# A change to a kernel

A Trainium2 kernel in raw Bass. Each change is traced through the code before it is run; then its result is given, and at the end why.

## The inputs

From the reference program:

~~~python
D_MODEL = 2048
BATCH = 1
SEQ = 128
DEPTH = 1
DEC_BATCH = 1
DEC_SEQ = 128
PAST_LEN = 128
GRID_W = 64
NORM_EPS = 1e-6
M_HEADS = 4
M_QK = 128
M_V = 256
M_CHUNK = 64
M_QK_W = M_HEADS * M_QK
M_V_W = M_HEADS * M_V
M_GATES = 4 * M_HEADS
A_HEADS = 16
A_KV = 4
A_GROUP = A_HEADS // A_KV
A_HD = 64
A_Q_W = A_HEADS * A_HD
A_KV_W = A_KV * A_HD
WINDOW = 128
ROPE_THETA = 10000.0
D_FF = 5632
N_MOD = 9
IN_SIZES = (M_QK_W, M_QK_W, M_V_W, M_V_W, M_GATES, A_Q_W, A_KV_W, A_KV_W, D_MODEL, D_MODEL)
IN_COLS = 2 * M_QK_W + 2 * M_V_W + M_GATES + A_Q_W + 2 * A_KV_W + 2 * D_MODEL
kernel_name = 'hybrid_mlstm_swa_flow_step'
~~~

The reference program's inputs, by name, type and shape:

~~~text
x_prompt: float32 [1, 128, 2048]
x_sample: float32 [1, 128, 2048]
cache_attn_k: float32 [1, 1, 128, 4, 64]
cache_attn_v: float32 [1, 1, 128, 4, 64]
state_mlstm_C: float32 [1, 1, 2, 4, 256, 128]
state_mlstm_n: float32 [1, 1, 2, 4, 128]
state_mlstm_m: float32 [1, 1, 2, 4]
c: float32 [1, 2048]
c_ctx: float32 [2048]
ada_w: float32 [1, 2048, 18432]
ada_b: float32 [1, 18432]
norm_ffn1_w: float32 [1, 2048]
ffn1_wi: float32 [1, 2048, 11264]
ffn1_wo: float32 [1, 5632, 2048]
norm_mix_w: float32 [1, 2048]
w_in: float32 [1, 2048, 8720]
mlstm_gate_b: float32 [1, 16]
mlstm_norm_w: float32 [1, 1024]
attn_q_norm_w: float32 [1, 64]
attn_k_norm_w: float32 [1, 64]
attn_sink: float32 [1, 16]
w_proj_m: float32 [1, 1024, 2048]
w_proj_a: float32 [1, 1024, 2048]
w_out: float32 [1, 2048, 2048]
norm_ffn2_w: float32 [1, 2048]
ffn2_wi: float32 [1, 2048, 11264]
ffn2_wo: float32 [1, 5632, 2048]
~~~

## The kernel

This version passes the check below. Parts that the changes do not touch are left out, as marked.

~~~python
from contextlib import ExitStack
import numpy as np
import concourse.bass as bass
from concourse import mybir
F32 = mybir.dt.float32
F32R = mybir.dt.float32r
ALU = mybir.AluOpType
ACT = mybir.ActivationFunctionType
AX = mybir.AxisListType
P = 128
D = 2048
KD = D // P
GROUPS = 2
CTX, LAT = 0, 1
TOK = GROUPS * P
CH = 512
NCH = D // CH
D_FF = 5632
FCH = D_FF // CH
MH, MQK, MV = 4, 128, 256
AH, AKV, HD = 16, 4, 64
NMOD = 9
EPS = 1e-6
GRID_W = 64
NEG = -3.0e38
IN_GATES = 2 * MH * MQK + 2 * MH * MV
VW = MV + 1
ZQ, ZK, ZV = 0, MH * MQK, 2 * MH * MQK
ZO = ZV + MH * VW
ZAQ = ZO + MH * MV
ZAK = ZAQ + AH * HD
ZAV = ZAK + AKV * HD
ZW = ZAV + AKV * HD
ZCH = (ZW - MH) // CH
NG = 4 * MH
# ... lines 36 to 45 left out
Z_ORDER = (0, 1, 2, 3, 6, 7, 8, 4, 5)
RAW, SPL = 4, 4
SH1, SC1, G1, SH2, SC2, G2, SH3, SC3, G3 = range(NMOD)
ADA_PRE = 8
PRE_CHUNKS = [v * 4 + q for q in range(4) for v in (SC1, SH1)] + [4 * G1]
QT = 6
C_ID, C_TRI, C_MASK, C_COS, C_SIN, C_SEL, C_TWO = 0, 128, 384, 640, 704, 768, 800
# ... lines 53 to 76 left out
        self.eng, self.sem, self.n = eng, sem, 0
    def __call__(self, *instructions):
        for ins in instructions:
# ... lines 80 to 82 left out
def build(nc, I, O):
    ctx = ExitStack()
    with ctx:
        def sem(name):
            return ctx.enter_context(nc.semaphore(name))
        def sems(name, n):
            return [sem(f"{name}{i}") for i in range(n)]
        BASE = (nc.sbuf_base + 63) // 64 * 64
        top = [BASE]
        def place(name, shape, dt=F32, at=None):
            if at is not None:
                top[0] = at
            size = 4 * int(np.prod(shape[1:]))
            t = nc.alloc_sbuf_tensor_at(name, shape, dt, offset=top[0])
            top[0] += (size + 31) // 32 * 32
            assert top[0] <= 229344, (name, top[0])
            return t
        x = place("x", [P, GROUPS, D])
# ... lines 101 to 106 stand in the diff
        adacols = place("adacols", [P, NMOD * KD, GROUPS])
        ctile = place("ctile", [P, KD, 32])
        normw = place("normw", [P, 3, KD])
# ... lines 110 to 116 left out
        SLOT = top[0]
        acc = place("acc", [P, GROUPS, D])
# ... lines 119 to 121 left out
        hT_hi = place("hT_hi", [P, 4, TOK], F32R)
        hT_lo = place("hT_lo", [P, 4, TOK], F32R)
        xm = place("xm", [P, KD, TOK], at=AFTER_ACC)
        Z = place("Z", [P, GROUPS, ZW], at=SLOT)
        SCR = top[0]
# ... lines 127 to 133 stand in the diff
        AFTER_ROWS = top[0]
        wg_raw = place("wg_raw", [P, KD, NG])
        wg = place("wg", [P, KD, 2, NG], F32R)
        AFTER_WG = top[0]
        gT = place("gT", [2 * NG, TOK], at=AFTER_ROWS)
        top[0] = AFTER_WG
        gateb = place("gateb", [P, NG])
        END = top[0]
        cache_k = place("cache_k", [P, AKV * HD])
        cache_v = place("cache_v", [P, AKV * HD])
        MN = top[0]
        m_normw = place("m_normw", [P, MH * MV])
        head_tmp = place("head_tmp", [P, AH, HD], at=MN)
        qk_w = place("qk_w", [P, 2, HD])
# ... lines 148 to 163 left out
        stat = place("stat", [P, 3, 2 * (AH + AKV)])
# ... lines 165 to 176 left out
        k_dup = place("k_dup", [P, 3, AKV, 2, HD], at=SCR)
        kTz_ctx = place("kTz_ctx", [P, AKV, 2, P])
        prob = place("prob", [P, 2, CH])
        kTz_lat = place("kTz_lat", [P, AKV, 2, 2 * P], at=SCR + 16480)
# ... lines 181 to 187 stand in the diff
        sga0 = Z[:, LAT, 0:GROUPS * CH].rearrange("p (g c) -> p g c", g=GROUPS)
        mix = place("mix", [P, GROUPS, D], at=SLOT + 16384)
        n_new = place("n_new", [2, MH * P], at=SCR + 16480 + 8256)
        ps = nc.alloc_psum_tensor("ps", [P, 8, CH], F32)
        gate_dram = nc.dram_tensor("gate_dram", (3, KD, GROUPS, P), F32).ap()
        ident = cst[:, C_ID:C_ID + P]
# ... lines 194 to 203 left out
        bias_zeroed, xm_act, acol_ready = sem("bias_zeroed"), sem("xm_act"), sem("acol_ready")
# ... lines 205 to 208 left out
        silu_done, h_done, hT_ps, hT_hi_ready, hT_lo_ready, acc_done = (
# ... lines 210 to 215 left out
        z_copied, misc_landed, mnorm_landed = sem("z_copied"), sem("misc_landed"), sem("mnorm_landed")
# ... lines 217 to 228 left out
            sem("v_wk_ready"), sem("state_ps"), sem("state_copied"), sem("state_copied_act"))
        h_var, h_root, hm_ready = sem("h_var"), sem("h_root"), sem("hm_ready")
# ... lines 231 to 236 stand in the diff
        score_ps, neg_max_ready, prob_ready, probT_ps, probT_ready, pv_done, sink_exp, ha_ready = (
            sem("score_ps"), sem("neg_max_ready"), sem("prob_ready"), sem("probT_ps"), sem("probT_ready"),
            sem("pv_done"), sem("sink_exp"), sem("ha_ready"))
        hcT_ps, hcT_hi_ready, hcT_lo_ready = sem("hcT_ps"), sem("hcT_hi_ready"), sem("hcT_lo_ready")
        sgm_ready, sga_ready, gm_used, ga_used, mix_ready = (
            sem("sgm_ready"), sem("sga_ready"), sem("gm_used"), sem("ga_used"), sem("mix_ready"))
        mixT_ps, mixT_hi_ready, mixT_lo_ready = sem("mixT_ps"), sem("mixT_hi_ready"), sem("mixT_lo_ready")
        state_stored, kv_stored, sink_arg = sem("state_stored"), sem("kv_stored"), sem("sink_arg")
# ... lines 245 to 251 left out
        def _(sp):
            def ada_load(n, tiles=range(4)):
                c = PRE_CHUNKS[n]
                if 0 in tiles:
                    at_least(sp, ada_rows_done, n - 1)
                    src = I["ada_b"][0:1, c * CH:(c + 1) * CH].broadcast_to([GROUPS, CH])
                    sp.dma_start(ada_bias[0:GROUPS, n % 2, :], src).then_inc(bias_landed[n % 2], 16)
                for q in tiles:
                    w = I["ada_w"][0].rearrange("(q k p) n -> q p k n", k=4, p=P)[q]
                    at_least(sp, ada_used, 4 * n + q - 3)
                    sp.dma_start(ada_w_sb[:, q, :, :], w[:, :, c * CH:(c + 1) * CH]).then_inc(ada_landed[q], 16)
# ... lines 263 to 267 left out
            def ffn(f, t0):
# ... lines 269 to 273 left out
                def ffn_out(j, ts, tx):
                    src = wo[0].rearrange("(q k p) n -> p q k n", k=4, p=P)
# ... lines 276 to 333 left out
        def _(pool):
# ... lines 335 to 371 left out
            pool.dma_start(O["new_mlstm_m"][0, 0:1, 0, :], mt[P - 1:P, 0, 0:MH]).then_inc(state_stored, 16)
            pool.dma_start(O["new_mlstm_m"][0, 0:1, 1, :], mt[0:1, 1, 0:MH]).then_inc(state_stored, 16)
# ... lines 374 to 378 left out
            pool.dma_start(O["new_mlstm_n"][0, 0].rearrange("d h k -> d (h k)"), n_new[:]).then_inc(state_stored, 16)
            pool.wait_ge(h_squared, GROUPS * MH)
            pool.memset(kTz_ctx[:], 0.0).then_inc(kT_zeroed, 1)
            pool.wait_ge(state_stored, 80)
            pool.memset(kTz_lat[:], 0.0).then_inc(kT_zeroed, 1)
# ... lines 384 to 397 stand in the diff
                z = Z[:, LAT, ZAQ + h0 * HD:ZAQ + h1 * HD].rearrange("p (h d) -> p h d", d=HD)
                z4, t4 = (t.rearrange("p h (a x f) -> p h a x f", a=2, x=2) for t in (z, head_tmp[:, 0:n, :]))
                for half in range(2):
                    for xx in range(2):
                        chain(pool.tensor_tensor(t4[:, :, half, xx, :], z4[:, :, half, 1 - xx, :],
                                                 sin[:, half, xx, :].unsqueeze(1).to_broadcast([P, n, HD // 4]), ALU.mult))
                chain(pool.tensor_tensor(z, z, cst[:, C_COS:C_COS + HD].unsqueeze(1).to_broadcast([P, n, HD]), ALU.mult))
                ins = pool.tensor_tensor(z, z, head_tmp[:, 0:n, :], ALU.add)
# ... lines 406 to 418 stand in the diff
            pool.memset(ada_bias[:], 0.0).then_inc(bias_zeroed, 1)
            pool.wait_ge(units_done, U_OUT)
            pool.wait_ge(gate_stored, 32)
            gate_load(1)
            pool.wait_ge(gate_rows_ready, FCH + 1)
            gate_store(2, 0)
            pool.wait_ge(gate_stored, 48)
            pool.wait_ge(ada_used, 4 * NMOD * NCH)
            pool.wait_ge(x_updated, 2 * NCH)
            gate_load(2)
        @blk.tensor
        def _(pe):
# ... lines 431 to 448 left out
            def ada_T(c):
                pe.wait_ge(ada_blk_ready, c + 1)
                pe.transpose(ps[:, 7, P:2 * P], ada_rows_sb[:, 0:P], ident).then_inc(ada_T_done, 1)
            def norm(s):
                for g in range(GROUPS):
                    pe.wait_ge(diag_ready, 2 * s + g + 1)
                    for j in range(8):
                        if s == 1 and g == 0 and j in (1, 7):
                            pe.wait_ge(acc_done, 44 + j // 7)
                        if s == 2 and g == 0 and j == 3:
                            pe.wait_ge(y_read, 1)
                        if g == LAT:
# ... lines 461 to 475 left out
            def unit(us, ux, hi, lo, kb, banks, first, last, halves=(0, 1), groups=(CTX, LAT)):
                pe.wait_ge(lo_ready, us + ux + 1)
                slot = us % SPL
                for kk in halves:
                    for g in groups:
                        a_hi = hi[:, kb + kk, g * P:(g + 1) * P]
                        a_lo = lo[:, kb + kk, g * P:(g + 1) * P]
                        out = ps[:, banks + g, :]
                        pe.matmul(out, a_hi, w_hi[:, slot, kk, :], start=(first and kk == 0), stop=False)
                        pe.matmul(out, a_hi, w_lo[:, slot, kk, :], start=False, stop=False)
                        mm = pe.matmul(out, a_lo, w_hi[:, slot, kk, :], start=False, stop=(last and kk == 1))
                if 1 in halves and LAT in groups:
                    mm.then_inc(units_done, 1)
                return mm
# ... lines 490 to 516 left out
            def ffn(f, u0, stage):
                def ffn_in(i, us, ux, ada=None):
# ... lines 519 to 543 left out
                    if not first:
                        pe.wait_ge(silu_done, FCH * f + i)
                    x_chunk(us, ux, 0, g_between, stage if first else None)
                    if not first:
                        pe.wait_ge(h_done, FCH * f + i)
                        pe.wait_ge(acc_done, 45 * f + 4 * i - 3)
                    x_chunk(us + 8, ux, 2, u_between)
                def ffn_out(j, us, ux, epilogue=False, between=None):
# ... lines 552 to 558 stand in the diff
                            else:
                                pe.wait_ge(h_done, FCH * f + j + 2)
# ... lines 561 to 566 stand in the diff
                    if epilogue:
                        for g in range(GROUPS):
                            for n in range(2, NCH):
                                for k in range(2):
                                    mm = unit(us + 2 * n + k, ux, hT_hi, hT_lo, 2 * k, (0, 6)[n - 2], k == 0, k == 1, groups=(g,))
                                if g == CTX:
                                    mm.then_inc(ctx_done, 1)
                def h_transposes(i):
                    pe.wait_ge(h_done, FCH * f + i + 1)
                    if not isinstance(i, int) or i:
# ... lines 577 to 581 left out
                    mm.then_inc(hT_ps, 1)
# ... lines 583 to 818 left out
            def new_norm():
                pe.wait_ge(inter_added, 8)
                for hd in range(MH):
                    mm = pe.matmul(ps[0:2, 4, hd * P:(hd + 1) * P], wk[:, hd, :], Z[:, CTX, ZK + hd * MQK:ZK + (hd + 1) * MQK],
                                   start=True, stop=True)
# ... lines 824 to 840 stand in the diff
                for kv in range(AKV):
                    mm = pe.transpose(ps[:, (4, 5, 0)[n], kv * P:(kv + 1) * P],
                                      k_dup[:, n, kv, :, :].rearrange("p a d -> p (a d)"), ident)
# ... lines 844 to 879 left out
            def attention(i):
                if i < 12:
                    scores(i)
                if 1 <= i <= 12:
                    prob_transposes(i - 1)
                if i >= 2:
                    values(i - 2)
# ... lines 887 to 906 left out
            for b in range(64):
# ... lines 908 to 943 left out
                if b == 15:
# ... lines 945 to 970 stand in the diff
                pe.wait_ge(sga_ready, n)
                x_chunk(U_MERGE + 8, ux, 2)
                pe.wait_ge(gm_used, n)
                for k in range(4):
                    unit(U_MERGE + 16 + k, ux, hcT_hi, hcT_lo, 2 * k, 4, k == 0, k == 3)
                pe.wait_ge(mix_ready, n)
                for k in range(4):
# ... lines 978 to 985 stand in the diff
                for k in range(8 if n < NCH - 1 else 4):
# ... lines 987 to 997 left out
        def _(act):
            chain = Chain(act, act_chain)
# ... lines 1000 to 1008 left out
            def ada_load(c, par, tiles=range(4)):
                src = I["ada_b"][0:1, bass.ds(c * CH, CH)].broadcast_to([GROUPS, CH])
                if 0 in tiles:
                    at_least(act, ada_rows_done, c - 1)
                    act.dma_start(ada_bias[0:GROUPS, par, :], src).then_inc(bias_landed[par], 16)
                for q in tiles:
                    w = I["ada_w"][0].rearrange("(q k p) n -> q p k n", k=4, p=P)[q]
                    at_least(act, ada_used, 4 * c + q - 3)
                    act.dma_start(ada_w_sb[:, q, :, :], w[:, :, bass.ds(c * CH, CH)]).then_inc(ada_landed[q], 16)
# ... lines 1018 to 1030 left out
            def norm0_quarter(q):
# ... lines 1032 to 1038 left out
                for b in range(2):
                    for g in range(GROUPS):
                        k = 4 * q + 2 + b
                        ins = act.activation(xm[:, k, g * P:(g + 1) * P], xm[:, k, g * P:(g + 1) * P], ACT.Identity,
# ... lines 1043 to 1047 left out
            def norm(s, sh, u0):
                base = 4 + 8 * (s - 1)
                def modulate(j, g):
                    act.wait_ge(norm_ps, norm_done(s, g, j))
                    for b in range(2):
                        k = 2 * j + b
                        ins = act.activation(xm[:, k, g * P:(g + 1) * P], ps[:, j, b * TOK + g * P:b * TOK + (g + 1) * P],
# ... lines 1055 to 1080 left out
                hi(7, 8)
            def ffn(f, u0):
# ... lines 1083 to 1088 stand in the diff
                        if not isinstance(i, int) or k or i:
                            split(us + k + AHEAD, ux)
# ... lines 1091 to 1098 stand in the diff
                            ada_load(ada + 2, 0, range(2) if last else range(4))
                        if k == 7:
                            act.wait_ge(units_done, us + ux + 8)
                            if not first:
                                act.wait_ge(h_done, FCH * f + i)
# ... lines 1104 to 1132 left out
                else:
                    ffn_in(0, u0, 0, g3={0: 4 * G3, 8: 4 * G3 + 1})
                    step(1, 0, g3={0: 4 * G3 + 2, 8: 4 * G3 + 3})
                with act.Fori(2, FCH - 1) as i:
                    step(i, (i - 1) * 24)
# ... lines 1138 to 1144 stand in the diff
                    root_table()
                    for n in range(2):
# ... lines 1147 to 1163 left out
            for n, name in enumerate(("c_ctx", "c", "norm_ffn1_w", "norm_mix_w", "norm_ffn2_w")):
                src = I[name].rearrange("(k p) -> k p", p=P) if len(I[name].shape) == 1 else \
# ... lines 1166 to 1192 left out
            def evict(n):
                c, banks = Z_ORDER[n], (0, 2, 0, 2, 6, 6, 6, 4, 6)[n]
                act.wait_ge(units_done, U_IN + 8 * n + 8)
                src = ps[:, banks:banks + 2, :]
                if c in (2, 3):
                    o = ZV + 2 * (c - 2) * VW
                    dst = Z[:, :, o:o + 2 * VW].rearrange("p g (h v) -> p g h v", h=2)[:, :, :, 0:MV]
                    src = src.rearrange("p g (h v) -> p g h v", h=2)
# ... lines 1201 to 1222 left out
            def decays_of(i):
# ... lines 1224 to 1226 left out
                for hd in range(MH):
                    ins = act.activation(decays[:, i % 2, hd, :], ps[:, 4 + i % 2, hd * P:(hd + 1) * P], ACT.Exp,
# ... lines 1229 to 1236 left out
            def exps(i):
                act.wait_ge(neg_max_ready, i + 1)
                at_least(act, probT_ps, i - 1)
                heads, keys = (4, P) if i < 4 else (2, 2 * P)
                for c in range(heads):
                    col = 4 * i + c if i < 4 else AH + 2 * (i - 4) + c
                    ins = act.activation(prob[:, i % 2, c * keys:(c + 1) * keys], ps[:, i % 2, c * keys:(c + 1) * keys],
                                         ACT.Exp, bias=neg_max[:, col:col + 1], accum_out=row_sum[:, col:col + 1])
                ins.then_inc(prob_ready, 1)
            def sink_exps(g):
                act.wait_ge(sink_arg, g + 1)
                act.activation(stat[:, 1, 0:AH], stat[:, 0, 0:AH], ACT.Exp).then_inc(sink_exp, 1)
# ... lines 1249 to 1252 left out
            for b in range(64):
# ... lines 1254 to 1266 left out
                if b == 15:
                    act.wait_ge(inter_added, 8)
                    for n in range(2):
                        act.wait_ge(state_ps, n + 1)
                        act.copy(c_new[:, 0, 4 * n:4 * n + 4, :].rearrange("p a k -> p (a k)"), ps[:, 2 + n, :]).then_inc(state_copied_act, 1)
                if b in (17, 18):
                    act.wait_ge(den_ready, 1)
                    for c in range(4 * (b - 17), 4 * (b - 17) + 4):
                        act.activation(num[:, c, 0:MV], num[:, c, 0:MV], ACT.Copy, scale=den[:, c:c + 1]).then_inc(fw_ready, 1)
                if b in (20, 21):
                    for c in range(4 * (b - 20), 4 * (b - 20) + 4):
                        g, o = c // MH, ZV + (c % MH) * VW
                        act.wait_ge(h_summed, c + 1)
                        act.activation(num[:, c, 0:MV], Z[:, g, o:o + MV], ACT.Square, accum_out=hstat[:, 0, c:c + 1]).then_inc(h_squared, 1)
                if b == 24:
                    act.wait_ge(h_var, 1)
                    act.activation(hstat[:, 2, :], hstat[:, 1, :], ACT.Sqrt).then_inc(h_root, 1)
# ... lines 1284 to 1300 stand in the diff
                    evict(4 + b // 8)
                if b == 47:
                    act.wait_ge(units_done, U_MERGE + 8)
                    act.activation(sgm[:], ps[:, 6:8, :], ACT.Sigmoid).then_inc(sgm_ready, 1)
                if b == 55:
                    act.wait_ge(units_done, U_MERGE + 16)
                    act.activation(sga0, ps[:, 6:8, :], ACT.Sigmoid).then_inc(sga_ready, 1)
            def blocks_hi(hi, src_ps, done):
                for j in range(8):
                    act.wait_ge(src_ps, j + 1)
                    act.copy(hi[:, 2 * j:2 * j + 2, :].rearrange("p a t -> p (a t)"), ps[:, j, :]).then_inc(done, 1)
            def merge(n, ux):
                for k in range(24):
                    split(U_MERGE + k + AHEAD, ux)
                    if k == 7:
                        act.wait_ge(units_done, U_MERGE + 8 + ux)
                        act.wait_ge(mix_ready, n)
                        act.activation(sgm[:], ps[:, 0:2, :], ACT.Sigmoid).then_inc(sgm_ready, 1)
                    if k == 15:
                        act.wait_ge(units_done, U_MERGE + 16 + ux)
                        act.activation(sga[:], ps[:, 2:4, :], ACT.Sigmoid).then_inc(sga_ready, 1)
            with act.Fori(1, NCH) as n:
                merge(n, n * 24)
# ... lines 1324 to 1329 stand in the diff
                    for g in range(GROUPS):
                        sumsq(2, n, g)
# ... lines 1332 to 1340 left out
        def _(dve):
            chain = Chain(dve, dve_chain)
# ... lines 1343 to 1361 left out
            def ada_cols(c):
                dve.wait_ge(ada_T_done, c + 1)
                at = PRE_CHUNKS[c] if isinstance(c, int) and c < ADA_PRE else c
# ... lines 1365 to 1387 left out
            def norm0_quarter(q):
# ... lines 1389 to 1395 left out
                for b in range(2):
                    for g in range(GROUPS):
                        k = 4 * q + b
                        ins = dve.tensor_scalar(xm[:, k, g * P:(g + 1) * P], xm[:, k, g * P:(g + 1) * P],
# ... lines 1400 to 1408 left out
            def norm(s, sh, u0):
                def modulate(j, g):
                    dve.wait_ge(norm_ps, norm_done(s, g, j))
                    for b in range(2):
                        k = 2 * j + b
                        ins = dve.tensor_scalar(xm[:, k, g * P:(g + 1) * P], ps[:, j, b * TOK + g * P:b * TOK + (g + 1) * P],
# ... lines 1415 to 1433 left out
                modulate(6, LAT)
                lows(4, 5)
                split(u0 + 3, 0)
# ... lines 1437 to 1446 stand in the diff
                        ada_rows(c, c % 2, 16 * (c // 2 + 1))
                    if v >= 7 and m == 2:
# ... lines 1449 to 1481 left out
                def ffn_out(j, us, ux, between=None):
                    for k in range(8):
                        split(us + k + AHEAD, ux)
                        if k % 2:
                            n = k // 2
                            c = slice(n * CH, (n + 1) * CH)
                            banks = 4 if n % 2 == 0 else 2
                            dve.wait_ge(units_done, us + ux + k + 1)
                            dve.wait_ge(acc_done, 45 * f + 4 * j + n + 1)
                            dve.tensor_tensor(acc[:, :, c], acc[:, :, c], ps[:, banks:banks + 2, :], ALU.add).then_inc(acc_done, 1)
                            if between:
                                between(n)
                def ffn_end(us):
                    done = 45 * f + 4 * (FCH - 1) + 1
                    cols = [slice(n * CH, (n + 1) * CH) for n in range(NCH)]
                    def gated(n):
                        c = cols[n]
                        chain(dve.tensor_tensor(acc[:, :, c], acc[:, :, c], gate_bc[:, :, c], ALU.mult))
                        return dve.scalar_tensor_tensor(x[:, :, c], acc[:, :, c], 0.5, x[:, :, c], ALU.mult, ALU.add)
                    def both(n):
                        c, banks = cols[n], (4, 2)[n]
                        dve.wait_ge(units_done, us + 2 * n + 2)
                        dve.tensor_tensor(acc[:, :, c], acc[:, :, c], ps[:, banks:banks + 2, :], ALU.add).then_inc(acc_done, 1)
                        dve.wait_ge(acc_done, done + n + 1)
                        gated(n).then_inc(x_updated, 1)
                    def third(g):
                        c = cols[2]
                        ins = dve.tensor_tensor(acc[:, g, c], acc[:, g, c], ps[:, g, :], ALU.add)
                        if g == LAT:
                            ins.then_inc(acc_done, 1)
                            dve.wait_ge(acc_done, done + 3)
                        else:
                            chain(ins)
                        chain(dve.tensor_tensor(acc[:, g, c], acc[:, g, c], gate_bc[:, g, c], ALU.mult))
                        dve.scalar_tensor_tensor(x[:, g, c], acc[:, g, c], 0.5, x[:, g, c], ALU.mult, ALU.add).then_inc(
                            x_updated if g == LAT else x_ctx, 1)
                    def fourth_gated(g):
                        return dve.tensor_tensor(acc[:, g, cols[3]], ps[:, 6 + g, :], gate_bc[:, g, cols[3]], ALU.mult)
                    def fourth_added(g):
# ... lines 1521 to 1527 stand in the diff
                    chain(gated(3))
# ... lines 1529 to 1751 left out
            def gated_head(c):
                g, o, v = c // MH, (c % MH) * MV, ZV + (c % MH) * VW
                zh = Z[:, g, v:v + MV]
                dve.wait_ge(zo_ready, 1)
                return dve.scalar_tensor_tensor(zh, zh, hstat[:, 3, c:c + 1], Z[:, g, ZO + o:ZO + o + MV], ALU.mult, ALU.mult)
            def key_columns(n):
                dst, o = ((kTz_ctx, 0), (kTz_lat, 0), (kTz_lat, P))[n]
                dve.wait_ge(kT_zeroed, 2)
                dve.wait_ge(atT_ps, 5 + n)
                for a in range(2):
                    r = slice(64 * a, 64 * a + 64)
                    ins = dve.tensor_copy(dst[r, :, a, o:o + P], ps[r, (4, 5, 0)[n], :].rearrange("p (k s) -> p k s", k=AKV))
                ins.then_inc(kT_copied, 1)
            def maxima(i):
                heads = 4 if i < 4 else 2
                col = 4 * i if i < 4 else AH + 2 * (i - 4)
                mx = neg_max[:, col:col + heads]
                dve.wait_ge(score_ps, i + 1)
                chain(dve.tensor_reduce(mx, ps[:, i % 2, :].rearrange("p (h s) -> p h s", h=heads), AX.X, ALU.max))
                chain(dve.tensor_tensor(mx, mx, sink[:, col % AH:col % AH + heads], ALU.max))
                dve.tensor_scalar(mx, mx, -1.0, None, ALU.mult).then_inc(neg_max_ready, 1)
            def probT_copy(i):
                dve.wait_ge(probT_ps, i + 1)
                at_least(dve, pv_done, i - 1)
                dve.tensor_copy(probT[:, i % 2, :], ps[:, 2 + i % 2, :]).then_inc(probT_ready, 1)
            def sink_args(g):
                dve.wait_ge(neg_max_ready, (4, 12)[g])
                dve.tensor_tensor(stat[:, 0, 0:AH], sink[:], neg_max[:, AH * g:AH * (g + 1)], ALU.add).then_inc(sink_arg, 1)
            def normalised(g):
# ... lines 1781 to 1784 left out
                dve.tensor_tensor(Z[:, g, ZAQ:ZAK].rearrange("p (h d) -> p h d", d=HD),
                                  ps[:, 4:6, :].rearrange("p a (h d) -> p (a h) d", d=HD),
                                  stat[:, 2, 0:AH].unsqueeze(2).to_broadcast([P, AH, HD]), ALU.mult).then_inc(ha_ready, 1)
            def mixed_lo(j):
                dve.wait_ge(hcT_hi_ready, j + 1)
                dve.tensor_tensor(hcT_lo[:, 2 * j:2 * j + 2, :].rearrange("p a t -> p (a t)"),
                                  ps[:, (0, 1, 2, 3, 2, 3, 0, 1)[j], :],
# ... lines 1792 to 1800 stand in the diff
                    dve.wait_ge(ada_used, 4 * 4 * G3)
                    dve.tensor_copy(CT[:, :, MV:MV + 1].rearrange("p n a -> p (n a)"), ps[:, 4, 40:40 + 2 * MH]).then_inc(CT_copied, 1)
# ... lines 1803 to 1832 left out
                if b in (21, 22):
                    dve.wait_ge(z_copied, 6)
                    head_squares(b - 21, 0, AH)
                if b == 23:
                    dve.wait_ge(h_squared, GROUPS * MH)
                    dve.tensor_scalar(hstat[:, 1, :], hstat[:, 0, :], 1.0 / MV, EPS, ALU.mult, ALU.add).then_inc(h_var, 1)
                if b == 24:
                    dve.wait_ge(z_copied, 7)
                    for g in range(GROUPS):
                        head_squares(g, AH, AKV)
                    dve.tensor_scalar(stat[:, 0, :], stat[:, 0, :], 1.0 / HD, EPS, ALU.mult, ALU.add).then_inc(qk_var, 1)
# ... lines 1844 to 1875 stand in the diff
                    dve.wait_ge(kv_stored, 32)
                if b == 59:
                    dve.wait_ge(units_done, U_MERGE + 20)
                    dve.wait_ge(sgm_ready, 1)
                    dve.tensor_tensor(sgm[:], sgm[:], ps[:, 4:6, :], ALU.mult).then_inc(gm_used, 1)
                if b == 63:
                    dve.wait_ge(units_done, U_MERGE + 24)
                    dve.wait_ge(sga_ready, 1)
                    dve.tensor_tensor(sga0, sga0, ps[:, 6:8, :], ALU.mult).then_inc(ga_used, 1)
                    dve.wait_ge(ga_used, 1)
                    dve.tensor_tensor(mix[:, :, 0:CH], sgm[:], sga0, ALU.add).then_inc(mix_ready, 1)
# ... lines 1887 to 1938 left out
def kernel(**inputs):
# ... lines 1940 to 1942 left out
    arrays, I, O = {}, {}, {}
    for name in INPUTS + ["consts"]:
        a = np.ascontiguousarray(shape_constants() if name == "consts" else inputs[name])
        arrays[f"in_{name}"] = a
        I[name] = nc.dram_tensor(f"in_{name}", a.shape, F32, kind="ExternalInput").ap()
    for name, shape in OUTPUTS:
        O[name] = nc.dram_tensor(f"out_{name}", shape, F32, kind="ExternalOutput").ap()
# ... lines 1950 to 1952 left out
~~~

## The check

Each version is built for the chip and then run in the instruction-level simulator with its race detector on. The run must end, and the outputs must be finite and agree with the reference within bounds. A version can fail by a data race, a semaphore race, a deadlock, NaN or inf, wrong values, a read of memory that it has not written, or a refusal by the build. The simulator fills memory that was never written with NaN and refuses most reads of bytes that still belong to an earlier tile.

## Change 1, to the kernel above

~~~diff
--- before.py
+++ after.py
@@ -101,6 +101,7 @@
         xT_hi = place("xT_hi", [P, KD, TOK], F32R)
         xT_lo = place("xT_lo", [P, KD, TOK], F32R)
         raw_w = place("raw_w", [P, RAW, 4, CH])
+        W_AT = top[0]
         w_hi = place("w_hi", [P, SPL, 2, CH], F32R)
         w_lo = place("w_lo", [P, SPL, 2, CH], F32R)
         cst = place("cst", [P, C_W])
@@ -127,7 +128,7 @@
         ada_w_sb = place("ada_w_sb", [P, 4, 4, CH])
         AFTER_ADA = top[0]
         gate_bc = place("gate_bc", [P, GROUPS, D], at=SCR + 16384)
-        y_tmp = place("y_tmp", [P, GROUPS, CH], at=SCR)
+        y_tmp = place("y_tmp", [P, GROUPS, CH], at=SCR + 32768 + 4096)
         top[0] = AFTER_ADA
         ada_bias = place("ada_bias", [P, 2, CH])
         ada_rows_sb = place("ada_rows_sb", [P, CH])
@@ -181,7 +182,7 @@
         qT = place("qT", [P, GROUPS, AH // 2, P], at=SCR + 16480 + 8256 + 2048)
         probT = place("probT", [P, 2, CH])
         assert top[0] <= END
-        hcT_hi = place("hcT_hi", [P, KD, TOK], F32R, at=SCR)
+        hcT_hi = place("hcT_hi", [P, KD, TOK], F32R, at=SCR + (W_AT - SCR) % 256)
         hcT_lo = place("hcT_lo", [P, KD, TOK], F32R)
         sgm = place("sgm", [P, GROUPS, CH], at=SLOT)
         sga = place("sga", [P, GROUPS, CH])
@@ -231,6 +232,7 @@
         ones_ready, zo_ready, qk_rinv, pool_chain, den_ready, fw_ready, h_summed, h_squared = (
             sem("ones_ready"), sem("zo_ready"), sem("qk_rinv"), sem("pool_chain"), sem("den_ready"), sem("fw_ready"),
             sem("h_summed"), sem("h_squared"))
+        ctx_scaled = sem("ctx_scaled")
         kT_zeroed, qk_var, qk_root, rope_done, k_dup_ready = (
             sem("kT_zeroed"), sem("qk_var"), sem("qk_root"), sem("rope_done"), sem("k_dup_ready"))
         atT_ps, qT_copied, kT_copied = sem("atT_ps"), sem("qT_copied"), sem("kT_copied")
@@ -384,14 +386,10 @@
             chain = Chain(pool, pool_chain)
             HN = AH + AKV
             pool.wait_ge(qk_rinv, 1)
-            for g in range(GROUPS):
-                z = Z[:, g, ZAQ:ZAV].rearrange("p (h d) -> p h d", d=HD)
-                chain(pool.tensor_tensor(z, z, stat[:, 2, HN * g:HN * (g + 1)].unsqueeze(2).to_broadcast([P, HN, HD]), ALU.mult))
-                for n, (h0, h1) in enumerate(((0, AH), (AH, HN))):
-                    ins = pool.tensor_tensor(z[:, h0:h1], z[:, h0:h1], qk_w[:, n:n + 1, :].to_broadcast([P, h1 - h0, HD]), ALU.mult)
-                    chain(ins)
-            pool.dma_start(O["new_attn_k"][0, 0].rearrange("s k d -> s (k d)"), Z[:, CTX, ZAK:ZAV]).then_inc(kv_stored, 16)
-            pool.dma_start(O["new_attn_v"][0, 0].rearrange("s k d -> s (k d)"), Z[:, CTX, ZAV:ZW]).then_inc(kv_stored, 16)
+            zl = Z[:, LAT, ZAQ:ZAV].rearrange("p (h d) -> p h d", d=HD)
+            chain(pool.tensor_tensor(zl, zl, stat[:, 2, HN:2 * HN].unsqueeze(2).to_broadcast([P, HN, HD]), ALU.mult))
+            for n, (h0, h1) in enumerate(((0, AH), (AH, HN))):
+                chain(pool.tensor_tensor(zl[:, h0:h1], zl[:, h0:h1], qk_w[:, n:n + 1, :].to_broadcast([P, h1 - h0, HD]), ALU.mult))
             sin = cst[:, C_SIN:C_SIN + HD].rearrange("p (a x f) -> p a x f", a=2, x=2)
             for h0, h1 in ((0, AH), (AH, HN)):
                 n = h1 - h0
@@ -406,13 +404,16 @@
                 if h0 == 0:
                     chain(ins)
             ins.then_inc(rope_done, 1)
+            pool.wait_ge(ctx_scaled, 3)
+            pool.dma_start(O["new_attn_k"][0, 0].rearrange("s k d -> s (k d)"), Z[:, CTX, ZAK:ZAV]).then_inc(kv_stored, 16)
+            pool.dma_start(O["new_attn_v"][0, 0].rearrange("s k d -> s (k d)"), Z[:, CTX, ZAV:ZW]).then_inc(kv_stored, 16)
             pool.wait_ge(rope_done, 1)
             pool.dma_start(m_normw[:], all_rows(I["mlstm_norm_w"], MH * MV)).then_inc(mnorm_landed, 16)
             pool.wait_ge(mnorm_landed, 16)
-            pool.wait_ge(z_copied, ZCH)
-            for g in range(GROUPS):
-                zo = Z[:, g, ZO:ZO + MH * MV]
-                ins = pool.tensor_tensor(zo, zo, m_normw[:], ALU.mult)
+            for c in range(2):
+                pool.wait_ge(z_copied, ZCH - 1 + c)
+                zo = Z[:, :, ZO + c * CH:ZO + (c + 1) * CH]
+                ins = pool.tensor_tensor(zo, zo, m_normw[:, c * CH:(c + 1) * CH].unsqueeze(1).to_broadcast([P, GROUPS, CH]), ALU.mult)
             ins.then_inc(zo_ready, 1)
             pool.wait_ge(mix_ready, NCH)
             pool.memset(acc[:], 0.0).then_inc(acc_done, 1)
@@ -552,7 +553,7 @@
                     for n in range(2 if epilogue else NCH):
                         banks = 4 if n % 2 == 0 else 2
                         if n == 0:
-                            pe.wait_ge(hT_lo_ready, FCH * f + j + 1)
+                            pe.wait_ge(hT_lo_ready, (FCH + 1) * f + j + 1)
                         elif n == 1:
                             if epilogue:
                                 pe.wait_ge(acc_done, 45 * f + 4 * j + 1)
@@ -561,6 +562,8 @@
                         else:
                             pe.wait_ge(acc_done, 45 * f + 4 * j + n)
                         for k in range(2):
+                            if n == 0 and k == 1 and epilogue:
+                                pe.wait_ge(hT_lo_ready, (FCH + 1) * f + j + 2)
                             unit(us + 2 * n + k, ux, hT_hi, hT_lo, 2 * k, banks, k == 0, k == 1)
                         if between:
                             between(n)
@@ -824,17 +827,19 @@
                 mm.then_inc(state_ps, 1)
             def attn_T(n):
                 if n == 0:
-                    pe.wait_ge(rope_done, 1)
+                    pe.wait_ge(ctx_scaled, 3)
                     pe.wait_ge(state_copied, 3)
                     pe.wait_ge(state_copied_act, 2)
                 g = n // 2
+                if n == 2:
+                    pe.wait_ge(rope_done, 1)
                 for j in range(4):
                     o = ZAQ + (4 * (n % 2) + j) * P
                     mm = pe.transpose(ps[:, n, j * P:(j + 1) * P], Z[:, g, o:o + P], ident)
                 mm.then_inc(atT_ps, 1)
             def keys_T(n):
-                pe.wait_ge(k_dup_ready, n + 1)
                 if n == 0:
+                    pe.wait_ge(k_dup_ready, 3)
                     pe.wait_ge(z_copied, 8)
                 if n == 2:
                     pe.wait_ge(qT_copied, 1)
@@ -945,26 +950,18 @@
                     new_state(2)
                     new_state(3)
                     new_norm()
-                if b == 36:
+                if b == 37:
                     for n in range(4):
                         attn_T(n)
-                if b == 37:
+                if b == 38:
                     for n in range(3):
                         keys_T(n)
-                if 39 <= b <= 52:
-                    attention(b - 39)
-                if b in (53, 54, 56, 57):
-                    j = 2 * (53, 54, 56, 57).index(b)
+                if 40 <= b <= 53:
+                    attention(b - 40)
+                if b in (54, 55, 57, 58):
+                    j = 2 * (54, 55, 57, 58).index(b)
                     mixed_T(j)
                     mixed_T(j + 1)
-            def blocks_T(at, done):
-                for j in range(8):
-                    if j == 6:
-                        pe.wait_ge(sgm_ready, 1)
-                    for b in range(2):
-                        for g in range(GROUPS):
-                            mm = pe.transpose(ps[:, j, b * TOK + g * P:b * TOK + (g + 1) * P], at(g, 2 * j + b), ident)
-                    mm.then_inc(done, 1)
             def merge(n, ux):
                 pe.wait_ge(sgm_ready, n)
                 x_chunk(U_MERGE, ux, 0)
@@ -978,8 +975,19 @@
                     unit(U_MERGE + 20 + k, ux, hcT_hi, hcT_lo, 8 + 2 * k, 6, k == 0, k == 3)
             with pe.Fori(1, NCH) as n:
                 merge(n, n * 24)
-            pe.wait_ge(mix_ready, NCH)
-            blocks_T(lambda g, k: mix[:, g, k * P:(k + 1) * P], mixT_ps)
+            for j in range(8):
+                if j == 0:
+                    pe.wait_ge(mix_ready, NCH - 1)
+                    pe.wait_ge(sga_ready, NCH)
+                if j == 4:
+                    pe.wait_ge(gm_used, NCH)
+                if j == 6:
+                    pe.wait_ge(mix_ready, NCH)
+                for b in range(2):
+                    for g in range(GROUPS):
+                        k = 2 * j + b
+                        mm = pe.transpose(ps[:, j, b * TOK + g * P:b * TOK + (g + 1) * P], mix[:, g, k * P:(k + 1) * P], ident)
+                mm.then_inc(mixT_ps, 1)
             for n in range(NCH):
                 if n >= 2:
                     pe.wait_ge(x_updated, NCH + n - 1)
@@ -1083,6 +1091,10 @@
                 def hT_hi_of(i):
                     act.wait_ge(hT_ps, FCH * f + i + 1)
                     act.copy(hT_hi[:].rearrange("p (a b) t -> p a (b t)", a=2), ps[:, 4:6, :]).then_inc(hT_hi_ready, 1)
+                def hT_hi_last():
+                    act.wait_ge(hT_ps, FCH * (f + 1))
+                    for a in range(2):
+                        act.copy(hT_hi[:, 2 * a:2 * a + 2, :].rearrange("p b t -> p (b t)"), ps[:, 4 + a, :]).then_inc(hT_hi_ready, 1)
                 def ffn_in(i, us, ux, ada=None, last=False, g3=None):
                     first = isinstance(i, int) and i == 0
                     for k in range(16):
@@ -1091,8 +1103,7 @@
                         if not first and k == (2 if isinstance(i, int) else 0):
                             hT_hi_of(i - 1)
                         if g3 is not None and k in g3:
-                            act.wait_ge(bias_zeroed, 2)
-                            ada_load(g3[k], g3[k] % 2)
+                            ada_load(g3[k], g3[k] % 2, range(2, 4) if g3[k] == 4 * G3 else range(4))
                         if ada is not None and k == 2:
                             ada_load(ada + 1, 1)
                         if ada is not None and k == 14:
@@ -1138,7 +1149,7 @@
                 step(FCH - 1, (FCH - 2) * 24, True)
                 for k in range(5):
                     if k == 0:
-                        hT_hi_of(FCH - 1)
+                        hT_hi_last()
                         act.wait_ge(h_done, FCH * f + FCH)
                     split(u0 + 16 + 24 * (FCH - 1) + k + AHEAD, 0)
                 if f == 0:
@@ -1284,17 +1295,17 @@
                 if b == 25:
                     act.wait_ge(qk_var, 1)
                     act.activation(stat[:, 1, :], stat[:, 0, :], ACT.Sqrt).then_inc(qk_root, 1)
-                if b == 37:
+                if b == 38:
                     for n in range(4):
                         act.wait_ge(atT_ps, n + 1)
                         act.copy(qT[:, n // 2, 4 * (n % 2):4 * (n % 2) + 4, :].rearrange("p a t -> p (a t)"),
                                  ps[:, n, :]).then_inc(qT_copied, 1)
-                if 40 <= b <= 51:
-                    exps(b - 40)
-                if b in (44, 51):
-                    sink_exps(b // 51)
-                if b in (54, 55, 57, 58):
-                    j = 2 * (54, 55, 57, 58).index(b)
+                if 41 <= b <= 52:
+                    exps(b - 41)
+                if b in (45, 52):
+                    sink_exps(b // 52)
+                if b in (55, 56, 58, 59):
+                    j = 2 * (55, 56, 58, 59).index(b)
                     mixed_hi(j)
                     mixed_hi(j + 1)
                 if b % 8 == 7 and b < 40:
@@ -1324,6 +1335,9 @@
             blocks_hi(xT_hi, mixT_ps, mixT_hi_ready)
             for k in range(8 * NCH - 3):
                 split(U_OUT + k + AHEAD, 0)
+                if k == 6:
+                    act.wait_ge(bias_zeroed, 2)
+                    ada_load(4 * G3, 0, range(2))
                 if k % 8 == 4 and k > 8:
                     n = k // 8 - 1
                     act.wait_ge(x_updated, NCH + n + 1)
@@ -1437,10 +1451,16 @@
                 lows(6, 7)
             def ffn(f, u0):
                 def hT_lo_of(i):
-                    dve.wait_ge(hT_hi_ready, FCH * f + i + 1)
+                    dve.wait_ge(hT_hi_ready, (FCH + 1) * f + i + 1)
                     dve.tensor_tensor(hT_lo[:].rearrange("p (a b) t -> p a (b t)", a=2), ps[:, 4:6, :],
                                       hT_hi[:].bitcast(F32).rearrange("p (a b) t -> p a (b t)", a=2),
                                       ALU.subtract).then_inc(hT_lo_ready, 1)
+                def hT_lo_last():
+                    for a in range(2):
+                        dve.wait_ge(hT_hi_ready, (FCH + 1) * f + FCH + a)
+                        dve.tensor_tensor(hT_lo[:, 2 * a:2 * a + 2, :].rearrange("p b t -> p (b t)"), ps[:, 4 + a, :],
+                                          hT_hi[:, 2 * a:2 * a + 2, :].bitcast(F32).rearrange("p b t -> p (b t)"),
+                                          ALU.subtract).then_inc(hT_lo_ready, 1)
                 def g3_step(v):
                     c, m = 4 * G3 + (v - 7) // 8, (v - 7) % 8
                     if v >= 7 and m == 0:
@@ -1521,7 +1541,7 @@
                         c = cols[3]
                         dve.scalar_tensor_tensor(x[:, g, c], acc[:, g, c], 0.5, x[:, g, c], ALU.mult, ALU.add).then_inc(
                             x_updated if g == LAT else x_ctx, 1)
-                    hT_lo_of(FCH - 1)
+                    hT_lo_last()
                     split(us + 3, 0)
                     dve.wait_ge(gate_landed, 32 * (2 * f + 1))
                     dve.wait_ge(acc_done, done)
@@ -1792,9 +1812,11 @@
                                   hcT_hi[:, 2 * j:2 * j + 2, :].bitcast(F32).rearrange("p a t -> p (a t)"),
                                   ALU.subtract).then_inc(hcT_lo_ready, 1)
             for b in range(64):
-                if 40 <= b <= 51:
-                    maxima(b - 40)
-                if b == 45:
+                if b in (39, 40):
+                    key_columns(2 * (b - 39))
+                if 41 <= b <= 52:
+                    maxima(b - 41)
+                if b == 46:
                     normalised(CTX)
                 split(U_B + b + AHEAD, 0)
                 if b == 0:
@@ -1844,32 +1866,42 @@
                 if b == 25:
                     dve.wait_ge(qk_root, 1)
                     dve.reciprocal(stat[:, 2, :], stat[:, 1, :]).then_inc(qk_rinv, 1)
-                if b == 26:
+                if b in (26, 27, 28):
+                    zc = Z[:, CTX, ZAQ:ZAV].rearrange("p (h d) -> p h d", d=HD)
+                    if b == 26:
+                        dve.wait_ge(qk_rinv, 1)
+                        dve.tensor_tensor(zc, zc, stat[:, 2, 0:HN].unsqueeze(2).to_broadcast([P, HN, HD]), ALU.mult).then_inc(ctx_scaled, 1)
+                    else:
+                        n, (h0, h1) = ((0, (0, AH)), (1, (AH, HN)))[b - 27]
+                        dve.wait_ge(ctx_scaled, 1)
+                        dve.tensor_tensor(zc[:, h0:h1], zc[:, h0:h1], qk_w[:, n:n + 1, :].to_broadcast([P, h1 - h0, HD]),
+                                          ALU.mult).then_inc(ctx_scaled, 1)
+                if b == 29:
                     dve.wait_ge(h_root, 1)
                     chain(dve.reciprocal(hstat[:, 3, :], hstat[:, 2, :]))
-                if b == 36:
-                    dve.wait_ge(rope_done, 1)
+                if b in (30, 31, 37):
+                    n = {30: 0, 31: 2, 37: 1}[b]
+                    src = (Z[:, CTX, ZAK:ZAV], Z[:, LAT, ZAK:ZAV], cache_k[:])[n]
+                    dve.wait_ge(ctx_scaled, 3)
                     dve.wait_ge(h_squared, GROUPS * MH)
-                    for n, src in enumerate((Z[:, CTX, ZAK:ZAV], Z[:, LAT, ZAK:ZAV], cache_k[:])):
-                        dve.tensor_copy(k_dup[:, n, :, :, :], src.rearrange("p (k d) -> p k d", d=HD).unsqueeze(2).to_broadcast([P, AKV, 2, HD])
-                                        ).then_inc(k_dup_ready, 1)
-                if b == 38:
-                    key_columns(0)
+                    if b == 37:
+                        dve.wait_ge(rope_done, 1)
+                    dve.tensor_copy(k_dup[:, n, :, :, :], src.rearrange("p (k d) -> p k d", d=HD).unsqueeze(2).to_broadcast([P, AKV, 2, HD])
+                                    ).then_inc(k_dup_ready, 1)
+                if b == 39:
                     key_columns(1)
-                if b == 39:
-                    key_columns(2)
-                if 41 <= b <= 52:
-                    probT_copy(b - 41)
-                if b in (44, 51):
-                    sink_args(b // 51)
-                if 44 <= b <= 51:
-                    ins = gated_head(b - 44)
-                    if b == 51:
+                if 42 <= b <= 53:
+                    probT_copy(b - 42)
+                if b in (45, 52):
+                    sink_args(b // 52)
+                if 45 <= b <= 52:
+                    ins = gated_head(b - 45)
+                    if b == 52:
                         ins.then_inc(hm_ready, 1)
-                if b == 53:
+                if b == 54:
                     normalised(LAT)
-                if b in (54, 55, 57, 58):
-                    j = 2 * (54, 55, 57, 58).index(b)
+                if b in (55, 56, 58, 59):
+                    j = 2 * (55, 56, 58, 59).index(b)
                     mixed_lo(j)
                     mixed_lo(j + 1)
                 if b == 58:
~~~

### Trace

1. The diff, in order.
- W_AT is a new marker. y_tmp moves from SCR to SCR+36864, and hcT_hi/hcT_lo shift by up to 255 bytes.
- A new semaphore, ctx_scaled, is added.
- Pool drops the CTX query/key scaling and keeps LAT. The kv DMAs move after the rotation and wait for ctx_scaled 3. The ZO product is split by column half.
- PE ffn_out: the hT_lo_ready counts use FCH+1, and a second wait comes before k == 1 of n == 0 in the epilogue.
- PE attn_T/keys_T waits change, attention work shifts one b later, and blocks_T is inlined with split waits.
- ACT: hT_hi_last makes two copies, banks 4 and 5. The G3 load is partly moved into the output phase. Attention steps shift by one.
- DVE: hT_lo_last makes two subtractions, CTX scaling runs at b = 26..28, k_dup is split over b = 30, 31, 37, and attention steps shift by one.

2. y_tmp. gate_bc covers SCR+16384..32768, since 2·2048·4 = 16384 bytes. ada_w_sb is 32768 bytes and ada_bias 4096. If ada_w_sb starts at SCR, which the left-out lines would settle, y_tmp lies on ada_rows_sb and clear of ada_w_sb q 0, 1. The early load is `range(2)` and ffn later loads `range(2, 4)`, so each q of that chunk is loaded once. The bias goes with tile 0, after `act.wait_ge(bias_zeroed, 2)`.

3. hcT shift. hcT_lo ends at SCR+32768+pad, inside qT (SCR+26784..34976). The first hcT write waits for transposes that PE issues after the last values(11), and matmuls complete in order. qT is read only by earlier PE work, so this closes.

4. ZO halves. ZO chunks are c = 4, 5, evicted at n = 7, 8. `pool.wait_ge(z_copied, ZCH - 1 + c)` gives 8 and 9 with ZCH = 4608/512 = 9. The broadcast shape [P, 2, 512] matches on all three operands. zo_ready still comes from the last product.

5. ctx_scaled. It reaches 1 after b = 26, 2 after 27 and 3 after 28, with DVE as the only incrementer. The products at 27 and 28 touch heads 0..16 and 16..20, and both wait for 1. PE, Pool and the k_dup copies wait for 3. Whether DVE has HN defined and has waited for qk_w is in left-out lines, so nothing rests on it.

6. k_dup. The map is b = 30 → n 0 (CTX), 31 → n 2 (cache_k), 37 → n 1 (LAT, after rope_done). `pe.wait_ge(k_dup_ready, 3)` holds all three transposes. PE attn_T(0) no longer implies rope_done and, through Pool, state_stored 80. ACT then writes qT at SCR+26784, and n_new ends exactly there (SCR+24736+2048). Which other scratch lay under qT is left out.

7. Attention shift. PE 37/38, ACT 38 and DVE 39/40 keep the one-step lag. maxima(0) is at 41 after scores(0) at PE 40. sink_args fires at 45 and 52, with neg_max_ready 4 and 12 reached at 44 and 52. mixed_T at 54, 55, 57, 58 feeds mixed_lo at 55, 56, 58, 59. Units at b = 56 + k need block k, and those at 60 + k need block 4 + k. Block 4 is ready at 58. No cycle appears in the printed order.

8. Inlined mix transposes. Blocks j = 0..3 write banks 0..3 after `sga_ready, NCH`, so both sigmoid reads are over. Their columns 0..1023 of mix come from merges 0 and 1, covered by mix_ready 3. j = 4 waits for gm_used 4 (banks 4, 5). j = 6 waits for mix_ready 4 (banks 6, 7, columns 1536 and up). Columns 1024..1535 used by j = 4, 5 are merge 2, also under mix_ready 3. Sound.

9. hT counts. Per ffn, hT_hi_of runs for i = 0..9 (10 increments) and hT_hi_last gives 2, so 12 = FCH+1. For f = 0 the last values are 11 and 12, and for f = 1 they are 23 and 24. DVE waits `(FCH + 1) * f + FCH + a`, which is 11 then 12. The counts agree.

10. What does the earlier PE start write? In the epilogue j = FCH-1 = 10, f = 0. At n = 0, `banks = 4 if n % 2 == 0 else 2` gives 4. PE waits for hT_lo_ready 11, meaning only a = 0 is finished: ACT copied bank 4, and DVE subtracted from bank 4. Then `unit(us + 2 * n + k, ux, hT_hi, hT_lo, 2 * k, banks, k == 0, k == 1)` runs with k = 0. Its operands hT[:, 0..1] are ready.

11. The output of that unit is `out = ps[:, banks + g, :]` for groups (CTX, LAT), so it writes banks 4 and 5. Bank 5 still holds the transposed h for a = 1. ACT reads it in `act.copy(..., ps[:, 4 + a, :])` and DVE in the a = 1 subtraction. Their completions are hT_hi_ready 12 and hT_lo_ready 12. PE waits for hT_lo_ready 12 only before k == 1, after all k = 0 matmuls have gone out, bank 5 included.

12. Does another wait cover it? unit waits for `lo_ready, us + ux + 1`. DVE calls split(us + 3) after hT_lo_last, but split us + 0 precedes it in this stream, so it orders nothing with the a = 1 subtraction. The acc_done wait belongs to n == 1. hT_lo_ready 11 is incremented by the a = 0 subtraction, which is issued before the a = 1 one. Nothing orders the bank 5 write after those reads.

13. Could the access be harmless? The k = 0 matmul on LAT has start=True and overwrites every column of bank 5 on all 128 partitions. The Trainium skill (PSUM) states that a TensorE write beside a ScalarE or VectorE read on one bank and quadrant is a collision the hardware does not arbitrate. If the write landed first, hT_lo for h blocks 2 and 3 would also be wrong.

14. Weighing. The bank 5 write against the a = 1 reads is unordered on every schedule, and it is met at the end of the first ffn, ahead of all the mixer changes. The left-out items of steps 5 and 6 come later or cannot be shown. The forecast is a data race on PSUM bank 5 between PE and the DVE/ACT reads.

Verdict before the run: it fails with a data race (chance of passing: 4 in 100).

### Result

The version failed with a data race.

~~~text
PsumBankConflict: PSUM bank conflict (core 0): PE WRITE(ps) and the earlier Activation READ(ps) both use PSUM bank 5, partitions 0-31, and nothing orders them: the earlier instruction is Activation instruction #428 and engine PE is only synchronized with Activation instructions through #427.
Prior Instruction I-6958 : ACT TensorCopy out=[dt.float32r@hT_hi_68_set+512:[[1024, 128], [1, 512]]] in=[dt.float32@ps_set+2560:[[4096, 128], [1, 512]]]  update:S[hT_hi_ready]++1
Current Instruction I-2385 :  PE Matmult out=[dt.float32@ps_set+2560:[[4096, 128], [1, 512]]] in=[dt.float32r@w_hi_53_set:[[4096, 128], [1, 512]], dt.float32r@hT_hi_68_set+128:[[1024, 128], [1, 128]]] start_tensor_calc=True stop_tensor_calc=False tile_size=(128, 128) tile_position=(0, 0) 
~~~

## Trying a fix

Steps 10 to 12 found this fault. PE matmul I-2385, the k = 0 unit's LAT half, writes bank 5 after hT_lo_ready 11, and nothing orders it after the second copy of `hT_hi_last`, I-6958 (Activation #428), which reads it; PE is synchronized only through #427. The later wait must precede the LAT half.

~~~diff
--- before.py
+++ after.py
@@ -563,7 +563,10 @@
                             pe.wait_ge(acc_done, 45 * f + 4 * j + n)
                         for k in range(2):
-                            if n == 0 and k == 1 and epilogue:
+                            if n == 0 and k == 0 and epilogue:
+                                unit(us, ux, hT_hi, hT_lo, 0, banks, True, False, groups=(CTX,))
                                 pe.wait_ge(hT_lo_ready, (FCH + 1) * f + j + 2)
-                            unit(us + 2 * n + k, ux, hT_hi, hT_lo, 2 * k, banks, k == 0, k == 1)
+                                unit(us, ux, hT_hi, hT_lo, 0, banks, True, False, groups=(LAT,))
+                            else:
+                                unit(us + 2 * n + k, ux, hT_hi, hT_lo, 2 * k, banks, k == 0, k == 1)
                         if between:
                             between(n)
~~~

The CTX half writes only bank 4, which the first copy and subtraction have released; the LAT half enters bank 5 after the second subtraction, itself ordered after the second copy. `unit` increments units_done only with LAT, so counts stay, and the weight slot is held until then. The wait depends on no later PE work. The remaining risk is a fault in the mixer changes, such as scratch overlaps in left-out lines, that this one hid. Chance of passing: 77 in 100.

The patched version passed the check.

The run confirms that the race is gone and that no other fault shows in the check; the patched version was not run on a chip. The patch cures the fault: the wait now stands before the epilogue's first write to bank 5. It gives up the LAT half of the early start and keeps the CTX half beside the second copy and subtraction. Giving n == 0 another bank pair, in PE and `both` alike and with the wait that frees that pair, is another place to mend.

## Why change 1 failed

The rule comes from the PSUM page of the Trainium skill: the hardware does not arbitrate a TensorE write against a ScalarE or VectorE read in one bank and quadrant, so a count that releases one bank releases no write to its neighbour. Before the change, one copy and one subtraction covered `ps[:, 4:6, :]`, and count 11 released both banks together. A chip would be exposed to error 1004 and wrong h values (not run).

The trace in hindsight. The forecast was right, and steps 10 to 12 decided it. The message names the ACT side of the pair; the DVE read in step 11 is as unordered by the printed code, but no run reported it. Step 2 was wrong that left-out lines settle where `ada_w_sb` starts: `SCR = top[0]` is line 126 and the `ada_w_sb` placement, printed in the diff, is line 127, so it starts at SCR. Step 5 left open the unseen `HN` and `qk_w` wait, and step 6 the unseen scratch under `qT`. The failing version was built, so `HN` is defined; its run did not settle the other two. The patched version, which leaves those lines alone, passed, so they raise no fault in the check.

To carry over. When one PSUM evacuation is split into per-bank pieces and a consumer starts after the first, check the banks the consumer writes as well as the operands it reads against the piece counted.
